# A change to a kernel

A Trainium2 kernel in raw Bass. Each change is traced through the code before it is run; then its result is given, and at the end why.

## The inputs

From the reference program:

~~~python
D_MODEL = 1024
BATCH = 1
SEQ = 512
DEPTH = 1
CHUNK = 64
N_HEADS = 8
HEAD_DIM = 64
D_ATTN = N_HEADS * HEAD_DIM
LEFT_CHUNKS = 8
BAND = (LEFT_CHUNKS + 1) * CHUNK
REL_CLIP = 128
N_REL = 2 * REL_CLIP + 1
D_CONV = D_MODEL // 2
CONV_W = 31
N_BRANCH = 2
D_IN = 2 * D_CONV + 3 * D_ATTN + N_BRANCH * D_MODEL
PEER_HEADS = 8
PEER_NKEYS = 128
PEER_N = PEER_NKEYS * PEER_NKEYS
PEER_DQ = 256
PEER_DH = PEER_DQ // 2
PEER_TOPK = 16
PEER_BLOCK = 128
EPS = 1e-6
NEG_INF = -1e30
kernel_name = 'hybrid_conv_chunkattn_peer_adaln'
_drawn_inputs = setup_inputs
def setup_inputs(seed: int = 0) -> dict:
    key = jax.random.key(seed)
    ks = jax.random.split(key, 24)
    f32 = jnp.float32
    def nrm(k, shape, scale):
        return jax.random.normal(k, shape, f32) * scale
    L, D = DEPTH, D_MODEL
    return {
        'x': nrm(ks[0], (BATCH, SEQ, D), 1.0),
        'c': nrm(ks[1], (BATCH, D), 1.0),
        'w_ada': nrm(ks[2], (L, D, 6 * D), 0.5 * D ** -0.5),
        'b_ada': nrm(ks[3], (L, 6 * D), 0.02),
        'norm1_g': 1.0 + nrm(ks[4], (L, D), 0.1),
        'norm2_g': 1.0 + nrm(ks[5], (L, D), 0.1),
        'w_in': nrm(ks[6], (L, D, D_IN), D ** -0.5),
        'conv_dw': nrm(ks[7], (L, CONV_W, D_CONV), CONV_W ** -0.5),
        'conv_b': nrm(ks[8], (L, D_CONV), 0.02),
        'conv_ln_g': 1.0 + nrm(ks[9], (L, D_CONV), 0.1),
        'conv_ln_b': nrm(ks[10], (L, D_CONV), 0.02),
        'w_conv_out': nrm(ks[11], (L, D_CONV, D), D_CONV ** -0.5),
        'q_norm_g': 1.0 + nrm(ks[12], (L, HEAD_DIM), 0.1),
        'k_norm_g': 1.0 + nrm(ks[13], (L, HEAD_DIM), 0.1),
        'rel_bias': nrm(ks[14], (L, N_HEADS, N_REL), 0.5),
        'w_attn_out': nrm(ks[15], (L, D_ATTN, D), D_ATTN ** -0.5),
        'w_out': nrm(ks[16], (L, D, D), D ** -0.5),
        'peer_wq': nrm(ks[17], (L, D, PEER_HEADS * PEER_DQ), D ** -0.5),
        'peer_keys': nrm(ks[18], (L, PEER_HEADS, 2, PEER_NKEYS, PEER_DH), PEER_DH ** -0.5),
        'peer_u': nrm(ks[19], (L, PEER_N, D), D ** -0.5),
        'peer_v': nrm(ks[20], (L, PEER_N, D), PEER_HEADS ** -0.5),
    }
def setup_inputs(seed=0):
    import zlib
    import numpy as np
    out = dict(_drawn_inputs(seed))
    spreads = {}
    factors = {'b_ada': 4.096,
     'norm1_g': 4.14,
     'norm2_g': 2.697,
     'conv_b': 8.0,
     'conv_ln_g': 4.216,
     'conv_ln_b': 23.077,
     'q_norm_g': 8.0,
     'k_norm_g': 8.0,
     'rel_bias': 4.995}
    for name, (base, spread) in spreads.items():
        noise = np.random.default_rng([zlib.crc32(name.encode()), seed]).standard_normal(out[name].shape)
        drawn = base * np.exp(spread * noise) if base else spread * noise
        out[name] = __import__('jax').numpy.asarray(drawn.astype(out[name].dtype))
    for name, factor in factors.items():
        out[name] = (out[name] * factor).astype(out[name].dtype)
    return out
~~~

## The kernel

This version passes the check below. Parts that the changes do not touch are left out, as marked.

~~~python
from contextlib import ExitStack
import numpy as np
import concourse.bass as bass
from concourse import mybir
ACT = mybir.ActivationFunctionType
ALU = mybir.AluOpType
AX = mybir.AxisListType
F32 = mybir.dt.float32
F32R = mybir.dt.float32r
U32 = mybir.dt.uint32
BF16 = mybir.dt.bfloat16
P = 128
T = 512
D = 1024
DC = D // P
TT = T // P
# ... lines 17 to 20 left out
TAPS = 31
CC = 4
PH = 8
# ... lines 24 to 27 left out
RING = 4
# ... lines 29 to 44 left out
WQ0 = WOUT0 + DC
FRONT = WQ0 + 2 * PH
SLABS = NKEY
TB = 32
SC = 5
AHEAD = (7, 11, 15)
LAG = 3
ND = T - P
DT = ND // P
GT = DT
PICKS = PH * TOPK
EARLY = 64
# ... lines 57 to 71 stand in the diff
def share(n, b):
    return range(n * b // G_UNITS, n * (b + 1) // G_UNITS)
FUSED = FRONT + EARLY
STEP0 = FUSED + 1
LAP = 4
LAPS = STEPS // LAP
PICKS_LAP = PICKS // LAPS
ROWS = 8
# ... lines 80 to 87 stand in the diff
ADA_FIRST = 2 * DC
def block_program(nc, w_front, w_ada, c_d, par_d, const_d, selt_d, x_d, toep_d, keys_d, u_d, v_d, u_rows_d, g_d, a_d, x2_d, out_d):
    ctx = ExitStack()
    with ctx:
        def sb(name, shape, dt=F32):
            return ctx.enter_context(nc.sbuf_tensor("sb_" + name, shape, dt))
        def sem(name):
            return ctx.enter_context(nc.semaphore(name))
        w_hi = sb("w_hi", [P, RING, 1024], F32R)
        w_lo = sb("w_lo", [P, RING, 1024], F32R)
        act_hi = sb("act_hi", [P, DC, T], F32R)
# ... lines 99 to 111 left out
        scr = sb("scr", [P, 13952])
        ident = const[:, 0:P]
# ... lines 114 to 119 left out
        def at(off, shape):
            n = int(np.prod(shape))
            v = scr[:, off:off + n]
            if len(shape) == 2:
                return v.rearrange("p (a b) -> p a b", b=shape[1])
            if len(shape) == 3:
                return v.rearrange("p (a b c) -> p a b c", b=shape[1], c=shape[2])
            return v
# ... lines 128 to 146 left out
        keys = at(8192, [2 * PH, NKEY])
        qf = at(10240, [2, T])
        wf = wide[:, :, :].rearrange("p a b -> p (a b)")
        def wat(off, n):
            return wf[:, off:off + n]
        sv = wat(0, 1024).rearrange("p (t c k) -> p t c k", t=TT, c=16)
        si = wat(1024, 1024).bitcast(U32).rearrange("p (t c k) -> p t c k", t=TT, c=16)
        top = wat(2048, 512).rearrange("p (t h k) -> p t h k", t=TT, h=PH)
        pos = wat(2560, 512).bitcast(U32).rearrange("p (t h k) -> p t h k", t=TT, h=PH)
        ijw = [at(o, [3, P]) for o in (12544, 11008)]
        rank = wat(3456, P).bitcast(BF16).rearrange("p (c k) -> p c k", c=2)
        ranku = wat(3712, 2 * P).bitcast(U32).rearrange("p (c k) -> p c k", c=2)
        sif = at(12928, [P]).bitcast(BF16)
        rank_eq = scr[:, 8192:8192 + 1024].bitcast(BF16)
        rank_of = scr[:, 9216:9216 + 1024].bitcast(BF16)
        mr = at(12928, [2, NKEY])
        cand = at(13184, [2, CANDS])
        cand2 = at(13440, [2, CANDS])
# ... lines 165 to 178 stand in the diff
        g_new = [tiles[s][1].rearrange("p (n b t) -> p n b t", b=4, t=TB) for s in range(2)]
        a_old = [tiles[s][2].rearrange("p (b t) -> p b t", b=4) for s in range(2)]
        cf = at(9216, [2, ND])
        rows_a = x[:, :, :].rearrange("p (s a) t -> p s (a t)", s=4)
        rows_b = wide[:, :, :].rearrange("p (s a) t -> p s (a t)", s=4)
        acc = at(10240, [1024])
        idx3 = at(13184, [2, P]).bitcast(U32)
        w3 = at(13440, [P])
        dot8 = at(13568, [2, PICKS_LAP])
        w8 = at(13584, [PICKS_LAP])
        dot_early = at(13592, [EARLY_DOTS])
        g3 = at(13696, [P])
# ... lines 191 to 199 stand in the diff
        def lap_used(lap):
            if isinstance(lap, int) and lap >= DOT_LAPS:
                return EARLY_DOTS + DOT_LAPS * (2 * PICKS_LAP) + (lap - DOT_LAPS) * PICKS_LAP
            return lap * (2 * PICKS_LAP) + EARLY_DOTS
        bank = [ctx.enter_context(nc.psum_tensor(f"bank{b}", [P, 512], F32)) for b in range(8)]
        SB = bank[0:4]
        STAT, XB = bank[1], (bank[2], bank[3])
        UB = bank[4:8]
        par_in = sem("par_in")
        ones_ok = sem("ones_ok")
# ... lines 210 to 224 left out
        w_split = sem("w_split")
# ... lines 226 to 236 left out
        a_pre = sem("a_pre")
# ... lines 238 to 272 left out
        ijt_cp = sem("ijt_cp")
        hot_ok = sem("hot_ok")
        g_ok = sem("g_ok")
        g_cp = sem("g_cp")
        ge_ok = sem("ge_ok")
# ... lines 278 to 282 left out
        x2_out = sem("x2_out")
        x2_in = sem("x2_in")
        idx_ok = sem("idx_ok")
        row_in = [sem(f"row_in{i}") for i in range(ROWS)]
        row_used = sem("row_used")
# ... lines 288 to 292 left out
        i2_ok = sem("i2_ok")
# ... lines 294 to 308 left out
        def _(sp):
# ... lines 310 to 312 left out
            def load(n, slot, src):
                if not isinstance(n, int) or n >= RING:
                    sp.wait_ge(w_split, n - RING + 1)
# ... lines 316 to 325 left out
            with sp.Fori(1, FRONT // RING) as turn:
                for slot in range(RING):
                    load(turn * RING + slot, slot, w_front[bass.ds(turn * RING + slot, 1)]).then_inc(w_in[slot], 16)
            with sp.Fori(0, EARLY // RING) as turn:
                for slot in range(RING):
                    load(turn * RING + (FRONT + slot), slot, u_d[bass.ds(turn * RING + slot, 1)]).then_inc(w_in[slot], 16)
            load(FUSED, FUSED % RING, u_d[EARLY:EARLY + 1]).then_inc(w_in[FUSED % RING], 16)
# ... lines 333 to 335 left out
            def old_g(lap, s, first=False):
                tile_free(lap, first)
                sp.dma_start(tiles[s][0], g_d[bass.ds(lap, 1)].rearrange("a p n m -> p (a n m)")).then_inc(old_in[s], 16)
# ... lines 339 to 342 left out
            def old_a(lap, s, first=False):
# ... lines 344 to 346 left out
                sp.dma_start(a_old[s], a_d[bass.ds(lap * LAP, LAP)].rearrange("a p t -> p a t")).then_inc(at_in[s], 16)
            def lap_loads(lap, s, first=False, last=False):
# ... lines 349 to 351 left out
                for k in range(LAP):
# ... lines 353 to 358 left out
                    if first and k == 0:
                        for i in range(2):
                            sp.wait_ge(gw_out[i], 16 * ND // TB // 2)
# ... lines 362 to 366 left out
                    if k == 1 and last:
                        sp.wait_ge(c_mul, 2 * LAP * (LAPS - 1))
                        sp.wait_ge(x2_out, 16)
# ... lines 370 to 382 left out
        def _(pool):
            nc.gpsimd.memset(u[:, :, 0:TAPS - 1], 0.0).then_inc(msk_ok, 1)
            for n in range(2):
                pool.wait_ge(w_round, n + 1)
                nc.gpsimd.tensor_tensor(w_lo[:, n, :], stage[:, n, :], w_hi[:, n, :].bitcast(F32),
                                        ALU.subtract).then_inc(w_split, 1)
            for m in range(DC):
                pool.wait_ge(a_hi, m + 1)
                nc.gpsimd.tensor_tensor(act_lo[:, m, :], nrm[:, NS[m % 4], :], act_hi[:, m, :].bitcast(F32),
                                        ALU.subtract).then_inc(a_lo, 1)
# ... lines 393 to 404 left out
            pool.dma_start(keys[:, :, :], keys_d).then_inc(keys_in, 16)
            def split_unit(n, slot):
                pool.wait_ge(w_round, n + 1)
                if isinstance(n, int):
                    pool.wait_ge(w_split, n)
                else:
                    pool.nop(nofuse=True)
                nc.gpsimd.tensor_tensor(w_lo[:, slot, :], stage[:, slot, :], w_hi[:, slot, :].bitcast(F32),
                                        ALU.subtract).then_inc(w_split, 1)
            for n in range(POOL_FIRST, WQ0 + 4):
# ... lines 415 to 425 stand in the diff
            def gather(slot, which, k):
                pool.indirect_dma_start(row(slot), None, v_rows_d if which else u_rows_d,
# ... lines 428 to 436 stand in the diff
                    for k in range(2):
                        pick = 2 * step_ + k + (0 if which else EARLY_DOTS)
# ... lines 439 to 448 stand in the diff
            act.wait_ge(w_in[slot], 16 * (n // RING + 1) if isinstance(n, int) else n[1])
            nn = n if isinstance(n, int) else n[0]
            if not isinstance(n, int) or n >= RING:
                act.wait_ge(w_used, nn - RING + 1)
            nc.scalar.activation(w_hi[:, slot, :], stage[:, slot, :], ACT.Copy).then_inc(w_round, 1)
        @block.scalar
        def _(act):
            act.dma_start(cond, c_d.to_broadcast([P, D])).then_inc(cond_in, 16)
            act.dma_start(par[:, :], par_d).then_inc(par_in, 16)
            act.dma_start(const[:, :], const_d).then_inc(par_in, 16)
# ... lines 459 to 483 left out
            def norm_chunk(m, done, scale, shift):
# ... lines 485 to 489 left out
                nc.scalar.activation(act_hi[:, m, :], nrm[:, NS[m % 4], :], ACT.Copy).then_inc(a_hi, 1)
# ... lines 491 to 495 left out
            def evac(n):
# ... lines 497 to 504 left out
                elif n < V0:
                    nc.scalar.activation(wide[:, n - QK0, :], pb, ACT.Copy).then_inc(qk_ok, 1)
# ... lines 507 to 513 left out
            for tt in range(TT):
# ... lines 515 to 518 left out
                nc.scalar.activation(vtok[:, tt, :], UB[tt][:, :], ACT.Copy).then_inc(v_ok, 1)
            for s in range(HEADS * TT + LAG + 1):
# ... lines 521 to 535 left out
                if 0 <= r < HEADS * TT:
# ... lines 537 to 541 left out
                    nc.scalar.activation(pt[:, h % 2, 0:q + 1, q * P:(q + 1) * P],
                                         UB[r % 2][:, 0:n].rearrange("p (b q) -> p b q", q=P),
                                         ACT.Copy).then_inc(pt_ok, 1)
                if r in (2 * TT, 4 * TT, 6 * TT):
                    pair = r // (2 * TT) - 1
                    act.wait_ge(o_ok, 2 * pair + 2)
                    nc.scalar.activation(mix_hi[:, CC + pair, :], UB[2 + pair % 2][:, :], ACT.Copy).then_inc(a_hi, 1)
                    hi += 1
            act.wait_ge(o_ok, HEADS)
            nc.scalar.activation(mix_hi[:, CC + 3, :], UB[3][:, :], ACT.Copy).then_inc(a_hi, 1)
# ... lines 552 to 555 left out
            def mix_evac(n):
                kind = MIX[n - MIX0]
                if kind[0] == "gate":
# ... lines 559 to 562 left out
                    nc.scalar.activation(gate[:, 2 * (m % 2) + br, :], UB[n % 4][:, :], ACT.Sigmoid).then_inc(sig_ok, 1)
            for n in range(MIX0, WOUT0):
# ... lines 565 to 573 left out
                if n == MIX0 + 2:
                    for i in range(CC):
# ... lines 576 to 579 left out
                        nc.scalar.activation(mix_hi[:, i, :], y[:, i, :], ACT.Copy).then_inc(a_hi, 1)
                        hi += 1
            def merged_round(m):
# ... lines 583 to 586 left out
                nc.scalar.activation(act_hi[:, m, :], wide[:, m, :], ACT.Copy).then_inc(a_hi, 1)
# ... lines 588 to 601 left out
            for m in range(DC):
                norm_chunk(m, DC, small[:, 16 + m:17 + m], mod[:, 3 * DC + m:3 * DC + m + 1])
                if m in (5, DC - 1):
                    half = int(m == DC - 1)
                    act.wait_ge(ht_ok, 4 * half + 4)
                    nc.scalar.activation(htok[:, half * 512:half * 512 + 512], XB[half][:, :], ACT.Copy).then_inc(ht_cp, 1)
            def wq_evac(c):
# ... lines 609 to 612 left out
                nc.scalar.activation(qf[:, c % 2, :], UB[n % 4][:, :], ACT.Copy).then_inc(qf_ok, 1)
            def ks_evac(c):
                act.wait_ge(ks_ok, c + 1)
                nc.scalar.activation(scores[:, :, c, :], XB[c % 2][:, :].rearrange("p (t k) -> p t k", t=TT),
                                     ACT.Copy).then_inc(sc_ok, 1)
# ... lines 618 to 623 left out
            wq_evac(2 * PH - 1)
            ks_evac(2 * PH - 2)
            ks_evac(2 * PH - 1)
            nc.scalar.activation(rank_of.rearrange("p (r c) -> p r c", c=P),
                                 iota16.rearrange("p (r o) -> p r o", o=1).to_broadcast([P, TOPK, P]),
                                 ACT.Copy).then_inc(ro_ok, 1)
            def slab(t, per, b, first=False):
                q = t * per + b
                if not first:
                    k = (b - 1) % 4
                    act.wait_ge(w_used, q + FRONT)
                    if not isinstance(q, int) or q >= 3:
                        act.wait_ge(a_out[k % 2], (t * (per // 2) + (b - 1) // 2) * 16)
                    nc.scalar.activation(ga[:, k % 2, :], UB[k][:, 0:ND], ACT.Gelu).then_inc(ge_ok, 1)
                turns = t * (per // 4) + (FRONT // RING + 1 + (b + 3) // 4)
                round_unit(act, (q + (FRONT + 3), turns * 16), (b + 3) % RING)
                if not first:
# ... lines 641 to 662 stand in the diff
                        if o == 0 and not (first and part < 2):
                            act.wait_ge(gw_out[s], it * (16 * TURN_TOKENS // TB // 2) + 16 * (part // 2))
                        act.wait_ge(g_ok, it * (TURN_TOKENS // 4) + (j + 1))
                        nc.scalar.activation(gb[:, s, :, o:o + 4], bank[j % 4][:, :].rearrange("p (t j) -> p j t", t=4),
                                             ACT.Copy).then_inc(g_cp, 1)
                        if o == TB - 4:
# ... lines 669 to 678 stand in the diff
                act.wait_ge(c_mul, idx + 1)
                act.wait_ge(w_used, unit - 3 * LAP + 1)
                nc.scalar.activation(mix_hi[:, pos % C_RING, 0:ND], cf[:, pos % 2, :], ACT.Copy).then_inc(c_hi, 1)
            def gelu_new(q, par, unit):
                act.wait_ge(w_used, unit + 1)
                nc.scalar.activation(ga[:, par, :], bank[6 + par][:, 0:ND], ACT.Gelu).then_inc(ge_ok, 1)
            def gelu_dots(lap, par):
                act.wait_ge(row_used, lap_used(lap) + (2 * PICKS_LAP - 2))
                nc.scalar.activation(g3[:, bass.ds(lap * PICKS_LAP + EARLY_DOTS, PICKS_LAP)], dot8[:, par, :], ACT.Gelu
                                     ).then_inc(g8_ok, 1)
            c_high(0, 0, STEP0)
            act.wait_ge(row_used, EARLY_DOTS)
            nc.scalar.activation(g3[:, 0:EARLY_DOTS], dot_early, ACT.Gelu).then_inc(g8_ok, AHEAD_LAPS)
            act.wait_ge(a_out[0], 16 * EARLY // 2)
            gelu_new(EARLY, 0, FUSED)
            def lap_ops(j, off, dots=True, last=False):
# ... lines 695 to 700 left out
                for k in range(LAP):
# ... lines 702 to 709 left out
                    if isinstance(lap, int) and lap == 0 and k == 0:
                        act.wait_ge(a_out[1], 16 * EARLY // 2)
# ... lines 712 to 722 left out
            for half in range(2):
                for tt in (0, 2):
                    act.wait_ge(o_sum, half * DT + tt + 1)
                    nc.scalar.activation(oend[:, tt, half * 512:half * 512 + 512], bank[half * DT + tt][:, :],
                                         ACT.Copy).then_inc(o_cp[half], 1)
        @block.vector
        def _(dve):
            count = {"step": 0}
            def link(ins):
                count["step"] += 1
                ins.then_inc(step, 1)
                dve.wait_ge(step, count["step"])
# ... lines 735 to 738 left out
            def split_unit(n, slot):
                dve.wait_ge(w_round, n + 1)
                nc.vector.tensor_tensor(w_lo[:, slot, :], stage[:, slot, :], w_hi[:, slot, :].bitcast(F32),
                                        ALU.subtract).then_inc(w_split, 1)
            lo = 0
            def lo_part(dst, src, hi_ap):
                nonlocal lo
                dve.wait_ge(a_hi, lo + 1)
                nc.vector.tensor_tensor(dst, src, hi_ap.bitcast(F32), ALU.subtract).then_inc(a_lo, 1)
# ... lines 748 to 774 left out
            def norm_scale(width):
                count["ms"] = count.get("ms", 0) + 1
                nc.vector.tensor_scalar(rstd, STAT[:, :], 1.0 / width, EPS, ALU.mult, ALU.add).then_inc(ms_ok, 1)
                dve.wait_ge(rt_ok, count["ms"])
                link(nc.vector.reciprocal(rstd, rstd))
            def normalised(first, beside):
                norm_scale(D)
                base = lo
                for m in range(DC + 2):
                    if m < DC:
# ... lines 785 to 788 left out
                        nc.vector.tensor_tensor(nrm[:, NS[m % 4], :], x[:, m, :], rstd, ALU.mult).then_inc(n_pre, 1)
# ... lines 790 to 808 left out
            def conv(first, n):
                for k in range(first, min(first + n, CC * TAPS)):
                    pair, k2 = divmod(k, 2 * TAPS)
                    w, i = k2 // 2, 2 * pair + k2 % 2
                    src, wt = u[:, i, w:w + T], col("dw", i * TAPS + w)
# ... lines 814 to 817 left out
                    else:
                        dve.wait_ge(tap_ok, k - 1)
                        ins = nc.vector.scalar_tensor_tensor(out=y[:, i, :], in0=src, scalar=wt, in1=y[:, i, :],
# ... lines 821 to 824 left out
            dve.wait_ge(w_split, 2)
            for n in range(MIX0):
# ... lines 827 to 831 left out
                if 0 <= j < QK0 and j % 2 == 1:
# ... lines 833 to 835 left out
                    nc.vector.tensor_tensor(u[:, i, TAPS - 1:], tmp[:, i % 2, :], UB[j % 4][:, :],
                                            ALU.mult).then_inc(u_ok, 1)
# ... lines 838 to 860 left out
            for s in range(HEADS * TT + 1):
                if s < HEADS * TT:
# ... lines 863 to 871 left out
                    nc.vector.tensor_scalar(small[:, 120 + s % 8:121 + s % 8], small[:, 112 + s % 8:113 + s % 8], -1.0,
                                            None, ALU.mult).then_inc(sb_ok, 1)
# ... lines 874 to 900 left out
            for i in range(CC):
                nc.vector.tensor_tensor(y[:, i, :], y[:, i, :], rstd, ALU.subtract).then_inc(y_ok, 1)
# ... lines 903 to 906 left out
            for i in range(CC):
                nc.vector.tensor_tensor(y[:, i, :], y[:, i, :], rstd, ALU.mult).then_inc(y_nrm, 1)
# ... lines 909 to 927 left out
            for n in range(WOUT0, WQ0 + 1):
# ... lines 929 to 932 left out
                if m >= 0:
                    dve.wait_ge(w_used, n)
                    nc.vector.scalar_tensor_tensor(out=x[:, m, :], in0=UB[(n - 1) % 4][:, :],
                                                   scalar=mod[:, 2 * DC + m:2 * DC + m + 1], in1=x[:, m, :],
                                                   op0=ALU.mult, op1=ALU.add).then_inc(x2_ok, 1)
# ... lines 938 to 967 left out
            def topk_pair(units):
                last = {}
                for u_, (tt, h) in enumerate(units):
                    chains = first_level(tt, h)
                    dve.wait_ge(step, max(chains.values()))
                    for a0, na, nb, off in CAND:
                        a = sv[:, tt, 2 * h, a0:a0 + na].rearrange("p (k o) -> p k o", o=1).to_broadcast([P, na, nb])
                        b = sv[:, tt, 2 * h + 1, 0:nb].rearrange("p (o k) -> p o k", o=1).to_broadcast([P, na, nb])
                        last[u_] = mark(nc.vector.tensor_tensor(cand[:, u_, off:off + na * nb].rearrange(
                            "p (a b) -> p a b", b=nb), a, b, ALU.add))
                for part in range(5):
                    for u_, (tt, h) in enumerate(units):
                        v, ix = top[:, tt, h, :], pos[:, tt, h, :]
                        dve.wait_ge(step, last[u_])
                        if part == 0:
                            ins = nc.vector.max(v[:, 0:8], cand[:, u_, :])
                        elif part == 1:
                            ins = nc.vector.max_index(ix[:, 0:8], v[:, 0:8], cand[:, u_, :])
                        elif part == 2:
                            ins = nc.vector.match_replace(cand2[:, u_, :], v[:, 0:8], cand[:, u_, :], LOWEST)
                        elif part == 3:
                            ins = nc.vector.max(v[:, 8:16], cand2[:, u_, :])
                        else:
                            ins = nc.vector.max_index(ix[:, 8:16], v[:, 8:16], cand2[:, u_, :])
                        last[u_] = mark(ins)
                dve.wait_ge(step, count["step"])
            def below_top(tt):
                link(nc.vector.tensor_copy(small[:, 80 + PH * tt:80 + PH * tt + PH], top[:, tt, :, 0]))
                nc.vector.tensor_tensor(top[:, tt, :, :], top[:, tt, :, :],
                                        small[:, 80 + PH * tt:80 + PH * tt + PH].rearrange(
                                            "p (h o) -> p h o", o=1).to_broadcast([P, PH, TOPK]), ALU.subtract
                                        ).then_inc(tk_ok, 1)
            def indices(tt, part):
# ... lines 1001 to 1034 left out
                if part == 2:
                    dve.wait_ge(te_ok, tt + 1)
                    e = top[:, tt, :, :]
                    link(nc.vector.tensor_reduce(small[:, 64:72], e, AX.X, ALU.add))
                    link(nc.vector.reciprocal(small[:, 72:80], small[:, 64:72]))
                    nc.vector.tensor_tensor(ijw[tt % 2][:, 2, :].rearrange("p (h k) -> p h k", h=PH), e,
                                            small[:, 72:80].rearrange("p (h o) -> p h o", o=1).to_broadcast(
                                                [P, PH, TOPK]), ALU.mult).then_inc(ijw_ok, 1)
                    dve.wait_ge(ijw_ok, tt + 1)
                    if tt == GT:
                        i3, j3 = ijw[tt % 2][:, 0, :], ijw[tt % 2][:, 1, :]
                        mark(nc.vector.scalar_tensor_tensor(out=idx3[:, 0, :], in0=i3, scalar=float(NKEY),
                                                            in1=j3, op0=ALU.mult, op1=ALU.add))
                        mark(nc.vector.scalar_tensor_tensor(out=idx3[:, 1, :], in0=j3, scalar=float(NKEY),
                                                            in1=i3, op0=ALU.mult, op1=ALU.add))
                        link(nc.vector.tensor_copy(w3, ijw[tt % 2][:, 2, :]))
                        nc.vector.memset(small[:, 61:62], 0.0).then_inc(idx_ok, 1)
            for h in range(PH):
# ... lines 1053 to 1093 stand in the diff
                nc.vector.tensor_tensor_reduce(row(slot), row(slot), htok[:, :], 1.0, 0.0, ALU.mult, ALU.add,
                                               out).then_inc(row_used, 1)
            def accumulate(slot, turns, seen, k):
                dve.wait_ge(row_in[slot], turns * 16)
                if seen is None:
                    dve.wait_ge(acc_zero, 1)
                else:
                    dve.wait_ge(row_used, seen)
                nc.vector.scalar_tensor_tensor(out=acc, in0=row(slot), scalar=w8[:, k:k + 1], in1=acc,
                                               op0=ALU.mult, op1=ALU.add).then_inc(row_used, 1)
            def c_product(idx, pos, a, g):
                if not isinstance(idx, int) or idx >= 2:
                    dve.wait_ge(c_lo, idx - 1)
                nc.vector.tensor_tensor(cf[:, pos % 2, :].rearrange("p (n t) -> p n t", t=TB),
                                        a.rearrange("p (n t) -> p n t", t=TB), g, ALU.mult).then_inc(c_mul, 1)
            def c_low(idx, pos):
                dve.wait_ge(c_hi, idx + 1)
                nc.vector.tensor_tensor(mix_lo[:, pos % C_RING, 0:ND], cf[:, pos % 2, :],
                                        mix_hi[:, pos % C_RING, 0:ND].bitcast(F32), ALU.subtract).then_inc(c_lo, 1)
            def old_product(idx, pos, turns, s, k):
                dve.wait_ge(old_in[s], turns * 16)
                dve.wait_ge(at_in[s], turns * 16)
                c_product(idx, pos, a_old[s][:, k, :], g_old[s][:, :, k, :])
            def new_product(idx, pos, turns, s, k, gelus):
                dve.wait_ge(new_in[s], turns * 16)
                dve.wait_ge(ge_ok, gelus)
# ... lines 1120 to 1143 stand in the diff
            c_low(0, 0)
            def lap_ops(j, off, dots=True, last=False):
                lap, s = j * 2 + off, off % 2
                turns, turns1 = j + (off // 2 + 1), j + ((off + 1) // 2 + 1)
                def split_at(c):
                    if not (last and c > 3 * LAP - 2):
                        split_unit(lap * (3 * LAP) + (STEP0 + c), (STEP0 + c) % RING)
                def add(k):
                    n = 4 * (k // 2) + 2 + k % 2 if dots else k
                    before = n - 1 if k % 2 or not dots else n - 3
                    if isinstance(lap, int) and lap == 0 and k == 0:
                        seen = None
                    elif isinstance(lap, int) and lap == DOT_LAPS and k == 0:
# ... lines 1157 to 1195 left out
            for half in range(2):
                dve.wait_ge(o_sum, half * DT + 2)
                nc.vector.tensor_copy(oend[:, 1, half * 512:half * 512 + 512], bank[half * DT + 1][:, :]).then_inc(o_cp[half], 1)
            dve.wait_ge(x2_in, 16)
            for m in range(DC):
                dve.wait_ge(t3_ok, m + 1)
                nc.vector.scalar_tensor_tensor(out=xend[:, m, :], in0=bank[(m + 6) % 8][:, :],
                                               scalar=mod[:, 5 * DC + m:5 * DC + m + 1], in1=xend[:, m, :],
                                               op0=ALU.mult, op1=ALU.add).then_inc(fin_ok, 1)
        @block.tensor
        def _(pe):
# ... lines 1207 to 1221 left out
            def unit(n):
                pe.wait_ge(w_split, n + 1)
                if n >= 4:
                    pe.wait_ge(*sums_read(n - 4))
                product(UB[n % 4][:, :], n % RING, range(DC), act_hi, act_lo).then_inc(w_used, 1)
            def pair_chunk(n, dc, first_lo):
                pe.wait_ge(a_lo, first_lo + dc + 1)
                w = slice(dc * P, (dc + 1) * P)
                for j in (n, n + 1):
                    if dc == 0:
                        pe.wait_ge(w_split, j + 1)
# ... lines 1233 to 1258 left out
            pe.wait_ge(w_split, MIX0)
# ... lines 1260 to 1321 left out
            def mix_unit(n):
# ... lines 1323 to 1329 left out
                pe.wait_ge(w_split, n + 1)
# ... lines 1331 to 1336 left out
                product(XB[m % 2][:, :], n % RING, range(CC, 2 * CC), mix_hi, mix_lo).then_inc(w_used, 1)
# ... lines 1338 to 1363 left out
            for m in range(DC + 2):
                if m < DC:
                    pe.wait_ge(a_pre, DC + m + 1)
                    nc.tensor.transpose(XB[m // 4][:, m % 4 * P:(m % 4 + 1) * P], nrm[:, NS[m % 4], GT * P:(GT + 1) * P],
                                        ident).then_inc(ht_ok, 1)
                if m >= 2:
                    pair_chunk(WQ0, m - 2, h2_lo)
            pe.wait_ge(keys_in, 16)
            key_scores(0)
            for c in range(2, 2 * PH):
                unit(WQ0 + c)
                key_scores(c - 1)
            key_scores(2 * PH - 1)
            pe.wait_ge(sc_ok, 2 * PH)
            def slab(t, per, b):
                q = t * per + b
                pe.wait_ge(w_split, q + (FRONT + 1))
                if isinstance(q, int) and q < 4:
                    pe.wait_ge(*sums_read(FRONT - 4 + q))
                else:
                    pe.wait_ge(ge_ok, q - 3)
                product(UB[b % 4][:, 0:ND], b % RING, range(DC), act_hi[:, :, 0:ND], act_lo[:, :, 0:ND]
# ... lines 1386 to 1415 stand in the diff
                            pe.wait_ge(g_cp, it * (TURN_TOKENS // 4) + (j - 3))
                        if t % HB == 0:
                            pe.wait_ge(hot_ok, it * (4 * TURN_BATCHES) + 4 * (n + 1))
                        for m in range(3):
                            last = nc.tensor.matmul(bank[j % 4][:, (t % 4) * P:(t % 4 + 1) * P],
                                                    hot_i[:, n % 2, t % HB // 2, :, t % 2],
                                                    hot_w[:, n % 2, m, t % HB // 2, :, t % 2],
# ... lines 1423 to 1432 stand in the diff
                pe.wait_ge(w_split, n + 1)
                pe.wait_ge(ge_ok, gelus)
                product(bank[6 + par][:, 0:ND], slot, range(DC), act_hi[:, :, 0:ND], act_lo[:, :, 0:ND]).then_inc(w_used, 1)
            def v_slab(n, slot, idx, c, first=False, final=False):
                pe.wait_ge(w_split, n + 1)
                pe.wait_ge(c_lo, idx + 1)
                for half in range(2):
                    w = slice(half * 512, half * 512 + 512)
                    for tt in range(DT):
                        out, t = bank[half * DT + tt][:, :], slice(tt * P, (tt + 1) * P)
                        nc.tensor.matmul(out, mix_hi[:, c, t], w_hi[:, slot, w], start=first, stop=False)
# ... lines 1444 to 1450 left out
            pe.wait_ge(g_cp, ND // 4)
# ... lines 1452 to 1466 left out
            pe.wait_ge(row_used, 2 * PICKS)
            for m in range(DC):
                pe.wait_ge(o_cp[m // 4], DT)
# ... lines 1470 to 1472 left out
                nc.tensor.transpose(out[:, ND:T], acc[:, m * P:(m + 1) * P], ident).then_inc(t3_ok, 1)
# ... lines 1474 to 1532 left out
~~~

## The check

Each version is built for the chip and then run in the instruction-level simulator with its race detector on. The run must end, and the outputs must be finite and agree with the reference within bounds. A version can fail by a data race, a semaphore race, a deadlock, NaN or inf, wrong values, a read of memory that it has not written, or a refusal by the build. The simulator fills memory that was never written with NaN and refuses most reads of bytes that still belong to an earlier tile. The race detector takes semaphore waits and drains, with what follows from them, as order. Queue order serves between TensorE's matmuls and transposes, except in the row-tile case below; on another engine it does not order a compute instruction's write after an earlier compute instruction's read, whatever the distance. It also counts as data races, when nothing orders them, two engines on one PSUM bank and 32-partition quadrant, reads included; two matmuls from different row tiles of one tiling mode into one bank and quadrant; and two Pool instructions in which different Q7 cores both read or both write the same 16 partitions, the cores being counted from each operand's start partition. A wait on an engine's compute instruction covers its earlier compute instructions. Most reads of SBUF or PSUM bytes last written under another tensor's name are refused, padding included.

## Change 1, to the kernel above

~~~diff
--- before.py
+++ after.py
@@ -57,15 +57,17 @@
 STEPS = SLABS - EARLY
 CAND = ((0, 1, 16, 0), (1, 3, 8, 16), (4, 12, 4, 40))
 CANDS = 88
-EXP_SLABS = {5: (0, 1, 2), 18: (3,)}
-LIST_SLABS = (10, 12)
-G_FIRST = 24
+EXP_SLAB = 15
+POOL_SLABS = 16
+LIST_SLAB = 17
+LIST_UNIT = 4
+PART_UNITS = (3, 5, 7)
+G_FIRST = 20
 G_UNITS = 12
 TURN_TOKENS = 4 * TB
 G_TURNS = ND // TURN_TOKENS
 G_LAST = G_FIRST + G_TURNS * G_UNITS
-POOL_FIRST, POOL_LAST = WQ0 + 2, FRONT + G_FIRST + 2
-LATE_LIST = DT - 1
+POOL_FIRST, POOL_LAST = WQ0 + 2, FRONT + POOL_SLABS
 assert G_LAST <= EARLY - 4 and G_FIRST % RING == 0
 HB = 8
 TURN_BATCHES = TURN_TOKENS // HB
@@ -80,8 +82,8 @@
 AHEAD_LAPS = 1
 EARLY_DOTS = AHEAD_LAPS * PICKS_LAP
 DOT_LAPS = LAPS - AHEAD_LAPS
-TURN_DOTS = 0
-LATE_DOTS = EARLY_DOTS - TURN_DOTS * G_TURNS
+assert TURN_TOKENS == P and G_FIRST + 2 == POOL_SLABS + 6
+EARLY_ROWS = (1, 2, 3)
 assert DOT_LAPS % 2 == 1
 C_RING = 8
 ADA = 6 * DC
@@ -165,14 +167,15 @@
         ranks = wat(3072, 3 * P).rearrange("p (c k) -> p c k", c=3)
         rstart, rstart2 = wat(3584, P), wat(3968, P)
         gb = at(0, [2, NKEY, TB])
-        hot_i = scr[:, 8192:9216].bitcast(BF16).rearrange("p (s a i b) -> p s a i b", s=2, a=HB // 2, b=2)
-        hot_j = wat(3072, 1024).bitcast(BF16).rearrange("p (s a i b) -> p s a i b", s=2, a=HB // 2, b=2)
-        hot_w = wat(0, 3072).bitcast(BF16).rearrange("p (s m a i b) -> p s m a i b", s=2, m=3, a=HB // 2, b=2)
-        iota2 = scr[:, 9216:9344].bitcast(BF16).rearrange("p (o i b) -> p o i b", o=1, b=2)
-        bw = scr[:, 9344:9920].bitcast(BF16).rearrange("p (m t) -> p m t", m=3)
+        xf = x[:, :, :].rearrange("p a b -> p (a b)")
+        hot_i = wat(0, 1024).bitcast(BF16).rearrange("p (s a i b) -> p s a i b", s=2, a=HB // 2, b=2)
+        hot_j = xf[:, 3072:4096].bitcast(BF16).rearrange("p (s a i b) -> p s a i b", s=2, a=HB // 2, b=2)
+        hot_w = xf[:, 0:3072].bitcast(BF16).rearrange("p (s m a i b) -> p s m a i b", s=2, m=3, a=HB // 2, b=2)
+        iota2 = at(13824, [P]).bitcast(BF16).rearrange("p (o i b) -> p o i b", o=1, b=2)
+        bw = scr[:, 12992:13184].bitcast(BF16).rearrange("p (m t) -> p m t", m=3)
         ijb = scr[:, 10240:10624].bitcast(BF16).rearrange("p (m t) -> p m t", m=2)
         wt = at(10624, [ND])
-        wrest = at(11392, [ND])
+        wrest = at(11392, [P])
         ga = at(11776, [2, ND])
         tiles = [[at((3 * s + k) * 4 * ND, [4 * ND]) for k in range(3)] for s in range(2)]
         g_old = [tiles[s][0].rearrange("p (n b t) -> p n b t", b=4, t=TB) for s in range(2)]
@@ -191,9 +194,11 @@
         xend = at(0, [DC, T])
         oend = at(3 * 4 * ND, [DT, 1024])
         def row(slot):
-            return rows_a[:, slot, :] if slot < 4 else rows_b[:, slot - 4, :]
+            return rows_b[:, slot, :] if slot < 4 else rows_a[:, slot - 4, :]
+        def early_fills(slot):
+            return sum(EARLY_ROWS[g % 3] == slot for g in range(EARLY_DOTS))
         def lap_row(lap, n):
-            turns = n // ROWS + 1 + (EARLY_DOTS // 4 if n % ROWS < 4 else 0)
+            turns = n // ROWS + 1 + early_fills(n % ROWS)
             if isinstance(lap, int) and lap >= DOT_LAPS:
                 return n % ROWS, DOT_LAPS * (2 * PICKS_LAP // ROWS) + (lap - DOT_LAPS) * (PICKS_LAP // ROWS) + turns
             return n % ROWS, lap * (2 * PICKS_LAP // ROWS) + turns
@@ -415,11 +420,9 @@
                 split_unit(n, n % RING)
             pool.wait_ge(a_pre, 2 * DC)
             pool.dma_start(x2_d.rearrange("c p t -> p c t"), x[:, :, :]).then_inc(x2_out, 16)
-            with pool.Fori(WQ0 // RING + 1, (FRONT + G_FIRST) // RING) as turn:
+            with pool.Fori(WQ0 // RING + 1, POOL_LAST // RING) as turn:
                 for slot in range(RING):
                     split_unit(turn * RING + slot, slot)
-            for n in range(FRONT + G_FIRST, POOL_LAST):
-                split_unit(n, n % RING)
             pool.wait_ge(x2_out, 16)
             pool.wait_ge(idx_ok, 1)
             v_rows_d = v_d.rearrange("j i d -> (j i) d")
@@ -428,9 +431,9 @@
                                         bass.IndirectOffsetOnAxis(ap=idx3[:, which, k:k + 1], axis=0)
                                         ).then_inc(row_in[slot], 16)
             for g in range(EARLY_DOTS):
-                if g >= 4:
-                    pool.wait_ge(row_used, g - 3)
-                gather(g % 4, 0, g)
+                if g >= 3:
+                    pool.wait_ge(row_used, g - 2)
+                gather(EARLY_ROWS[g % 3], 0, g)
             n = 0
             for step_ in range(STEPS):
                 for which in range(2):
@@ -439,10 +442,10 @@
                         if pick < PICKS:
                             if n >= ROWS:
                                 pool.wait_ge(row_used, EARLY_DOTS + n - ROWS + 1)
-                            elif n < 4:
-                                pool.wait_ge(row_used, EARLY_DOTS + n - 3)
-                            elif n == 4:
+                            elif n == 0:
                                 pool.wait_ge(g_ok, ND // 4)
+                            elif n == 1:
+                                pool.wait_ge(row_used, EARLY_DOTS)
                             gather(n % ROWS, which, pick)
                             n += 1
         def round_unit(act, n, slot):
@@ -641,22 +644,24 @@
                     act.wait_ge(ge_ok, q)
                     src, dst = ga[:, k % 2, :], a_d[bass.ds(q - 1, 1)].rearrange("a p t -> p (a t)")
                     act.dma_start(dst, src).then_inc(a_out[k % 2], 16)
-            def list_copies(tt):
+            def list_copies(tt, pos):
                 act.wait_ge(ijt_ok, tt + 1)
                 for c in range(3):
                     dst = wt[:, tt * P:(tt + 1) * P] if c == 2 else ijb[:, c, tt * P:(tt + 1) * P]
-                    nc.scalar.activation(dst, XB[tt % 2][:, c * P:(c + 1) * P], ACT.Copy).then_inc(ijt_cp, 1)
+                    nc.scalar.activation(dst, UB[pos][:, c * P:(c + 1) * P], ACT.Copy).then_inc(ijt_cp, 1)
             for q in range(G_FIRST):
                 slab(0, 4, q, q == 0)
-                for tt in EXP_SLABS.get(q, ()):
+                for tt in range(TT if q == EXP_SLAB else 0):
                     act.wait_ge(tk_ok, tt + 1)
                     v = top[:, tt, :, :].rearrange("p h k -> p (h k)")
                     nc.scalar.activation(v, v, ACT.Exp).then_inc(te_ok, 1)
-                if q - 1 in LIST_SLABS:
-                    list_copies(LIST_SLABS.index(q - 1))
+                if q - 1 == LIST_SLAB:
+                    list_copies(0, (LIST_SLAB + 2) % 4)
             def g_turn(it, first):
                 for b in range(G_UNITS):
                     slab(it, G_UNITS, G_FIRST + b)
+                    if b == LIST_UNIT + 1 and it + 1 < DT:
+                        list_copies(it + 1, (LIST_UNIT + 2) % 4)
                     for j in [2 * n + k for n in share(TURN_BATCHES, b) for k in range(2)]:
                         part, o = divmod(4 * j, TB)
                         s = part % 2
@@ -669,10 +674,8 @@
                             act.wait_ge(g_cp, it * (TURN_TOKENS // 4) + (j + 1))
                             act.dma_start(g_d[:, :, bass.ds(it * (TURN_TOKENS // TB) + part, 1), :].rearrange("a p n m -> p a (n m)"),
                                           gb[:, s, :, :].rearrange("p (a b) t -> p a (b t)", b=4)).then_inc(gw_out[s], 16)
-            g_turn(0, True)
-            list_copies(LATE_LIST)
-            with act.Fori(1, G_TURNS) as it:
-                g_turn(it, False)
+            for it in range(G_TURNS):
+                g_turn(it, it == 0)
             for q in range(G_LAST, EARLY + 1):
                 slab(0, 4, q)
             def c_high(idx, pos, unit):
@@ -1053,41 +1056,38 @@
                 topk_pair([(0, h), (1, h)])
                 if h % 2:
                     topk_pair([(2, h - 1), (2, h)])
-            for tt in range(3):
+            for h in range(0, PH, 2):
+                topk_pair([(GT, h), (GT, h + 1)])
+            for tt in range(TT):
                 below_top(tt)
             dve.wait_ge(ro_ok, 1)
+            dve.wait_ge(w_split, POOL_LAST)
             for tt in range(2):
                 for part in range(3):
+                    n = POOL_LAST + 3 * tt + part
+                    split_unit(n, n % RING)
                     indices(tt, part)
-            for h in range(0, PH, 2):
-                topk_pair([(GT, h), (GT, h + 1)])
-            below_top(GT)
-            for tt in range(2, TT):
-                for part in range(3):
-                    indices(tt, part)
-            def weight_parts(t0, t1):
-                t = slice(t0 * P, t1 * P)
-                link(nc.vector.tensor_copy(bw[:, 0, t], wt[:, t]))
-                link(nc.vector.tensor_tensor(wrest[:, t], wt[:, t], bw[:, 0, t], ALU.subtract))
-                link(nc.vector.tensor_copy(bw[:, 1, t], wrest[:, t]))
-                link(nc.vector.tensor_tensor(bw[:, 2, t], wrest[:, t], bw[:, 1, t], ALU.subtract))
-            dve.wait_ge(ijt_cp, 3 * LATE_LIST)
+            def weight_parts(tt):
+                dve.wait_ge(ijt_cp, 3 * tt + 3)
+                t = wt[:, tt * P:(tt + 1) * P]
+                link(nc.vector.tensor_copy(bw[:, 0, :], t))
+                link(nc.vector.tensor_tensor(wrest, t, bw[:, 0, :], ALU.subtract))
+                link(nc.vector.tensor_copy(bw[:, 1, :], wrest))
+                link(nc.vector.tensor_tensor(bw[:, 2, :], wrest, bw[:, 1, :], ALU.subtract))
             link(nc.vector.tensor_copy(iota2, iota.rearrange("p (o i b) -> p o i b", o=1, b=1).to_broadcast([P, 1, P, 2])))
-            weight_parts(0, LATE_LIST)
-            dve.wait_ge(w_split, POOL_LAST)
             def hot_batch(it, n, first):
                 s = n % 2
                 if not (first and n < 2):
                     dve.wait_ge(g_ok, it * (TURN_TOKENS // 4) + 2 * (n - 1))
-                def of_batch(v):
-                    return v[:, bass.ds(it * TURN_TOKENS + n * HB, HB)].rearrange(
+                def of_batch(v, first_token):
+                    return v[:, first_token + n * HB:first_token + (n + 1) * HB].rearrange(
                         "p (a o b) -> p a o b", o=1, b=2).to_broadcast([P, HB // 2, P, 2])
                 every = iota2.to_broadcast([P, HB // 2, P, 2])
-                nc.vector.tensor_tensor(hot_j[:, s, :, :, :], every, of_batch(ijb[:, 1, :]), ALU.is_equal).then_inc(i2_ok, 1)
-                nc.vector.tensor_tensor(hot_i[:, s, :, :, :], every, of_batch(ijb[:, 0, :]), ALU.is_equal).then_inc(hot_ok, 1)
+                nc.vector.tensor_tensor(hot_j[:, s, :, :, :], every, of_batch(ijb[:, 1, :], it * TURN_TOKENS), ALU.is_equal).then_inc(i2_ok, 1)
+                nc.vector.tensor_tensor(hot_i[:, s, :, :, :], every, of_batch(ijb[:, 0, :], it * TURN_TOKENS), ALU.is_equal).then_inc(hot_ok, 1)
                 dve.wait_ge(i2_ok, it * TURN_BATCHES + (n + 1))
                 for m in range(3):
-                    nc.vector.tensor_tensor(hot_w[:, s, m, :, :, :], hot_j[:, s, :, :, :], of_batch(bw[:, m, :]), ALU.mult
+                    nc.vector.tensor_tensor(hot_w[:, s, m, :, :, :], hot_j[:, s, :, :, :], of_batch(bw[:, m, :], 0), ALU.mult
                                             ).then_inc(hot_ok, 1)
             def dot(slot, turns, out):
                 dve.wait_ge(row_in[slot], turns * 16)
@@ -1120,24 +1120,20 @@
                 c_product(idx, pos, ga[:, k % 2, :], g_new[s][:, :, k, :])
             dve.wait_ge(ht_cp, 2)
             def early_dot(g):
-                dot(g % 4, g // 4 + 1, dot_early[:, g:g + 1])
+                dot(EARLY_ROWS[g % 3], g // 3 + 1, dot_early[:, g:g + 1])
             def g_turn(it, first):
+                weight_parts(it)
                 for b in range(G_UNITS):
                     split_unit(it * G_UNITS + (FRONT + G_FIRST + b + 2), (b + 2) % RING)
                     for n in share(TURN_BATCHES, b):
                         hot_batch(it, n, first)
-                    for g in share(TURN_DOTS, b):
-                        early_dot(TURN_DOTS * it + g)
-            late_turn = LATE_LIST * P // TURN_TOKENS
+                    if b in PART_UNITS and it + 2 < TT:
+                        indices(it + 2, PART_UNITS.index(b))
             for it in range(G_TURNS):
-                if it == late_turn:
-                    dve.wait_ge(ijt_cp, 3 * DT)
-                    weight_parts(LATE_LIST, DT)
                 g_turn(it, it == 0)
             for b in range(EARLY - G_LAST):
                 split_unit(FRONT + G_LAST + b + 2, (b + 2) % RING)
-                for g in range(LATE_DOTS * b // (EARLY - G_LAST), LATE_DOTS * (b + 1) // (EARLY - G_LAST)):
-                    early_dot(TURN_DOTS * G_TURNS + g)
+                early_dot(b)
             nc.vector.memset(acc, 0.0).then_inc(acc_zero, 1)
             split_unit(FUSED + 2, (FUSED + 2) % RING)
             old_product(0, 0, 1, 0, 0)
@@ -1386,30 +1382,28 @@
                         ).then_inc(w_used, 1)
             for q in range(4):
                 slab(0, 4, q)
-            def lists(tt):
+            def lists(tt, q):
                 pe.wait_ge(ijw_ok, tt + 1)
-                if tt == LATE_LIST:
-                    pe.wait_ge(g_cp, TURN_TOKENS // 4)
+                pe.wait_ge(ge_ok, q - 1)
                 for c in range(3):
-                    last = nc.tensor.transpose(XB[tt % 2][:, c * P:(c + 1) * P], ijw[tt % 2][:, c, :], ident)
+                    last = nc.tensor.transpose(UB[(q + 2) % 4][:, c * P:(c + 1) * P], ijw[tt % 2][:, c, :], ident)
                 last.then_inc(ijt_ok, 1)
-            with pe.Fori(1, LIST_SLABS[0] // 4) as turn:
+            with pe.Fori(1, LIST_SLAB // 4) as turn:
                 for b in range(4):
                     slab(turn, 4, b)
-            listed = (LIST_SLABS[-1] // 4 + 1) * 4
-            for q in range(LIST_SLABS[0] // 4 * 4, listed):
+            for q in range(LIST_SLAB // 4 * 4, G_FIRST):
+                if q == LIST_SLAB + 2:
+                    pe.wait_ge(ijt_cp, 3)
                 slab(0, 4, q)
-                if q in LIST_SLABS:
-                    lists(LIST_SLABS.index(q))
-            with pe.Fori(listed // 4, G_FIRST // 4) as turn:
-                for b in range(4):
-                    slab(turn, 4, b)
-            pe.wait_ge(ijt_cp, 3 * LATE_LIST)
+                if q == LIST_SLAB:
+                    lists(0, q)
             def g_turn(it, first):
                 for b in range(G_UNITS):
+                    if b == LIST_UNIT + 2 and it + 1 < DT:
+                        pe.wait_ge(ijt_cp, 3 * it + 6)
                     slab(it, G_UNITS, G_FIRST + b)
-                    if b == 0 and not first:
-                        pe.wait_ge(ijt_cp, 3 * DT)
+                    if b == LIST_UNIT and it + 1 < DT:
+                        lists(it + 1, it * G_UNITS + G_FIRST + b)
                     for t in [n * HB + k for n in share(TURN_BATCHES, b) for k in range(HB)]:
                         j, n = t // 4, t // HB
                         if t % 4 == 0 and not (first and j < 4):
@@ -1423,10 +1417,8 @@
                                                     start=(m == 0), stop=(m == 2))
                         if t % 4 == 3:
                             last.then_inc(g_ok, 1)
-            g_turn(0, True)
-            lists(LATE_LIST)
-            with pe.Fori(1, G_TURNS) as it:
-                g_turn(it, False)
+            for it in range(G_TURNS):
+                g_turn(it, it == 0)
             for q in range(G_LAST, EARLY):
                 slab(0, 4, q)
             def new_slab(n, slot, par, gelus):
~~~

### Trace

1. Hunks in diff order.
 - Constants: one exp slab (15), one list slab (17), `LIST_UNIT = 4`, `PART_UNITS = (3, 5, 7)`, `G_FIRST` 24 to 20, `POOL_LAST` now FRONT+16. `EARLY_ROWS = (1, 2, 3)` appears.
 - Buffers: `hot_i` moves to `wat(0, 1024)`, `hot_j` and `hot_w` into `x`, `iota2` to scr 13824. `bw` shrinks to 3 x 128 bf16 at scr 12992, and `wrest` shrinks to 128 floats.
 - `row`: slots 0-3 are now `wide`, 4-7 are `x`. `lap_row` counts early fills.
 - Pool: splits end at FRONT+16, the early gathers use three slots, and the first lap gathers get new waits on `g_ok` and `row_used`.
 - ACT: `list_copies` reads a `UB` bank, all exps come at slab 15, and the G turns become a Python loop.
 - DVE: all top-k first, then splits FRONT+16..21, one before each part of `indices(0)` and `indices(1)`. `weight_parts(tt)` runs once a turn, and `indices(2)` and `indices(3)` sit inside turns 0 and 1.
 - PE: `lists` transposes into `UB[(q + 2) % 4]`, with `ijt_cp` waits before that bank's next slab.

2. Derived numbers: T = 512, P = 128, so ND = 384, DT = GT = 3, TURN_TOKENS = 128, G_TURNS = 3, TURN_BATCHES = 16, G_LAST = 20 + 36 = 56. The assertion 56 <= 60 holds, 20 % 4 is 0, and 20 + 2 = 16 + 6. EARLY - G_LAST is 8, so `early_dot(b)` for b = 0..7 matches 8 early dots if PICKS_LAP is 8 (128 picks over 64/4 = 16 laps). That closes.

3. scr ranges, in floats: `iota2` 13824..13952 ends exactly at the tensor's end, and `g3` ends at 13824. `bw` 12992..13184 sits between `sif` (ends 12992) and `idx3` (starts 13184). It overlaps `mr`, whose top-k work is over before the turns. `ijw[0]` is 12544..12928 and `ijw[1]` 11008..11392; `wt` ends at 11008 and `wrest` is 11392..11520. No live overlap appears.

4. Deadlock around slab 15-18? DVE waits `w_split` >= FRONT+16. Pool's last split needs `w_round` FRONT+16, which ACT gives at slab 12. ACT at slab 15 rounds FRONT+18 first, then waits for `tk_ok`, which DVE gives before that wait. DVE's split of FRONT+18 precedes `indices(0, 2)` and needs the rounding ACT did before the exps. FRONT+19..21 need ACT slabs 16..18. PE's `lists(0)` after slab 17 needs `ijw_ok` 1, already given by `indices(0, 2)`. The chain advances.

5. List banks. At q = 17, `lists` writes `UB[3]`, which held slab 15. `pe.wait_ge(ge_ok, q - 1)` is 16, so the gelus of slabs 0..15 are complete. Slab 19, the next into `UB[3]`, waits `ijt_cp` 3. In turn 0, b = 4, q = 24: the bank is `UB[2]`, which held slab 22, and `ge_ok` 23 covers it. Slab 26 (b = 6) waits `ijt_cp` 6. ACT copies at b = 5 from `(4 + 2) % 4 = 2`. Turn 1 shifts by 12, a multiple of 4. These close.

6. `ijw` reuse. `indices(2)` writes `ijw[0]` in turn 0. `weight_parts(0)` waited `ijt_cp` 3, after PE's reads of it. `indices(3)` writes `ijw[1]` in turn 1, after `weight_parts(1)` waited 6. Closed.

7. Early gathers write `wide` floats 1024..4096, where `si`, `top`, `pos` and the rank scratch lie. Pool waits `idx_ok` 1, signalled at the end of `indices(3, 2)` in turn 1, b = 7, so those tables are finished. Slot 0 (`hot_i`) and slots 4-7 (`hot_w`, `hot_j`) are filled only after `pool.wait_ge(g_ok, ND // 4)` = 96, when all G matmuls have run. Closed.

8. Who last used `x` before `hot_j` and `hot_w` are written? `pool.dma_start(x2_d.rearrange(...), x[:, :, :]).then_inc(x2_out, 16)` reads all of it. Formerly the Pool gathers overwrote `x` after `pool.wait_ge(x2_out, 16)`. Now DVE overwrites it in `hot_batch(0, 0)`. The printed DVE waits before that are `w_split` POOL_LAST, `ro_ok`, `te_ok`, `ijw_ok` and `ijt_cp`. Pool's splits up to POOL_LAST are issued after the DMA but before Pool's wait on it, so `w_split` says nothing about its completion. By the Trainium skill, a DMA's data has moved only when its semaphore reaches the full 16. The printed `x2_out` waits are SP's (last lap) and Pool's. Some DVE lines are left out, so a wait there cannot be excluded. On the printed lines this is an unordered DMA read against a DVE write.

9. Does the reuse of the single-turn `bw` have an order? Formerly `weight_parts(t0, t1)` wrote disjoint columns for each call. Now each turn writes the same 128 columns.
 - Turn 0: `weight_parts(0)` writes `bw[:, 0..2, :]`. `share(16, 11)` is range(14, 16), so batches 14 and 15 run in the last unit. They read `bw` through `of_batch(bw[:, m, :], 0)`, batch 15 at columns 120..127, with three `.then_inc(hot_ok, 1)`.
 - Turn 1 begins at once with `weight_parts(1)`: `dve.wait_ge(ijt_cp, 6)`, then `nc.vector.tensor_copy(bw[:, 0, :], t)`.

10. Could that wait cover the reads? The sixth `ijt_cp` increment comes from ACT's `list_copies(1)` at b = 5 of turn 0, after PE's `lists(1)` at b = 4. At that point PE is only known to have consumed the batches of units 0-4, range(0, 6) in all. Nothing about batch 15 is implied.
 - The wait in batch 15, `g_ok` >= 2 * 14 = 28, covers matmuls of batches up to 13.
 - Its other wait, `i2_ok` 16, precedes the three `hot_w` multiplies.
 - The `link` wait on `step` comes after the `bw[:, 0, :]` copy.
 - No split stands between, since `split_unit` of turn 1 follows `weight_parts`.
 So the copy writes `bw[:, 0, 120:128]` with no wait on the read by batch 15, m = 0. Batch 14's read of columns 112..119 is likewise uncovered, because nothing waits on `hot_ok` or on `g_ok` 30 and above. Both instructions are on VectorE, where queue order does not order a write after an earlier read. Turn 2 repeats this. These lines are all printed.

11. `iota2` and `wrest` for contrast: `iota2` is written once. `wrest` is rewritten by `weight_parts(1)` after its earlier reads were linked. `hot_j`, `hot_i` and `hot_w` alternate halves under `g_ok` waits, at turn 1 also: n = 0 waits 32 - 2 = 30, batch 14's end. Those close, which leaves `bw` alone without such a wait among the DVE buffers.

12. Weighing: the `bw` write-after-read stands on printed lines on every schedule. The `x` overwrite before `x2_out` is met earlier in the program, and holds unless an unprinted DVE line waits. Both are data races. Deadlock, bank reuse and space closed. The forecast is a data race.

Verdict before the run: it fails with a data race (chance of passing: 5 in 100).

### Result

The version failed with a data race.

~~~text
RaceCondition: Single-core race (core 0)
WRITE(sb_x) without proper synchronization with prior op READ(sb_x) that updates x2_out to 16, but this WRITE only waited on x2_out >= 0. The prior op is SDMA packets on SWDGE queue 0 (qPoolDynamic) engines 0,1,2,3,4,5,6,7,8,9,10,11,12,13,14,15 (#41 on engine 0).
Prior Instruction I-669 :  PL DMACopy wait:S[a_pre]>=16 out=[dt.float32@x2_scratch_set:[[512, 128], [65536, 8], [1, 512]]] in=[dt.float32@sb_x_set:[[4096, 128], [512, 8], [1, 512]]] queue=qPoolDynamic mode=Copy oob_is_err=True cce_op=AluOpType.bypass single_packet=False ant_dge_precooked=False  update:S[x2_out]+=16
Current Instruction I-5930 : DVE TensorTensor out=[dt.bfloat16@sb_x_set+6144:[[8192, 128], [1, 1024]]] in=[dt.bfloat16@sb_scr_set+27648:[[27904, 128], [0, 4], [1, 256]], dt.bfloat16@sb_scr_set+20864:[[27904, 128], [2, 4], [0, 128], [1, 2]]] op=AluOpType.is_equal  update:S[i2_ok]++1
~~~

## Trying a fix

Step 8 found this: I-669 is Pool's DMA of `x` to `x2_d`, and I-5930 is the first `hot_j` write, waiting on x2_out >= 0. Step 10's race on `bw` is mended too: before turns 1 and 2 rewrite it, `hot_ok` must reach 64 and 128, four per batch.

~~~diff
--- before.py
+++ after.py
@@ -1070,4 +1070,6 @@
             def weight_parts(tt):
                 dve.wait_ge(ijt_cp, 3 * tt + 3)
+                if tt:
+                    dve.wait_ge(hot_ok, 4 * TURN_BATCHES * tt)
                 t = wt[:, tt * P:(tt + 1) * P]
                 link(nc.vector.tensor_copy(bw[:, 0, :], t))
@@ -1076,4 +1078,5 @@
                 link(nc.vector.tensor_tensor(bw[:, 2, :], wrest, bw[:, 1, :], ALU.subtract))
             link(nc.vector.tensor_copy(iota2, iota.rearrange("p (o i b) -> p o i b", o=1, b=1).to_broadcast([P, 1, P, 2])))
+            dve.wait_ge(x2_out, 16)
             def hot_batch(it, n, first):
                 s = n % 2
~~~

The DVE now waits for all 16 increments before it writes `hot_j` or `hot_w`, and for the last `hot_w` multiply before `bw` is rewritten. The DMA depends only on earlier work, and the DVE itself gives every counted `hot_ok`, so neither wait should deadlock. No space changes. The risk left is a second fault in the unprinted parts of `indices`, which now runs inside the turns, or in the moved buffers. Chance of passing: 77 in 100.

The patched version failed with a data race.

~~~text
RaceCondition: Single-core race (core 0)
WRITE(sb_scr) without proper synchronization with prior op READ(sb_scr) which is DVE instruction #1215, but this WRITE is only synchronized with DVE instructions through #1213.
Prior Instruction I-5967 : DVE TensorTensor wait:S[i2_ok]>=5 out=[dt.bfloat16@sb_x_set:[[8192, 128], [1, 1024]]] in=[dt.bfloat16@sb_x_set+6144:[[8192, 128], [1, 1024]], dt.bfloat16@sb_scr_set+26016:[[27904, 128], [2, 4], [0, 128], [1, 2]]] op=AluOpType.mult  update:S[hot_ok]++1
Current Instruction I-5973 : DVE TensorCopy out=[dt.bfloat16@sb_scr_set+25856:[[27904, 128], [1, 8], [8, 32]]] in=[dt.uint32@sb_wide_set+1536:[[4096, 128], [1, 256]]]  update:S[step]++1
~~~

### A second try, on top of the first

The run no longer reports the `x` race, so another fault hidden behind it shows. The prior op is batch 4 of turn 0 reading `bw` at bf16 offset 26016, float 13008. The current op is a DVE copy into `sif`, 256 bf16 from offset 25856, which are floats 12928..13056. It is I-5973, likely in `indices(2, 0)`. Step 3 ends `sif` at 12992, but `at(12928, [P])` takes 128 floats before the bitcast. The change put `bw` at 12992..13184, so 64 floats coincide, and `indices` now runs inside turns 0 and 1. A wait alone would let `sif` overwrite weights that later batches read, so `bw` needs its own bytes. The shrunken `wrest` ends at 11520 and `ga` starts at 11776. `bw` needs 192 floats, so 11520..11712 holds it.

~~~diff
--- before.py
+++ after.py
@@ -173,5 +173,5 @@
         hot_w = xf[:, 0:3072].bitcast(BF16).rearrange("p (s m a i b) -> p s m a i b", s=2, m=3, a=HB // 2, b=2)
         iota2 = at(13824, [P]).bitcast(BF16).rearrange("p (o i b) -> p o i b", o=1, b=2)
-        bw = scr[:, 12992:13184].bitcast(BF16).rearrange("p (m t) -> p m t", m=3)
+        bw = scr[:, 11520:11712].bitcast(BF16).rearrange("p (m t) -> p m t", m=3)
         ijb = scr[:, 10240:10624].bitcast(BF16).rearrange("p (m t) -> p m t", m=2)
         wt = at(10624, [ND])
~~~

The new range lies in the part of the old `wrest` that the change freed, clear of `wrest`, `ga`, `ijw`, `wt` and `acc`, so `sif` and the weights no longer share bytes. Both waits of the first try stay. The old `wrest` was written only after every `indices` call, so an unprinted scratch there is possible but no printed name points to one. Another fault later in the turns is the larger risk. Chance of passing: 77 in 100.

The patched version passed the check.

The run bears out both causes, though `indices(2, 0)` as the writer stays a guess at left-out lines; the patched version was not run on a chip. It cures the `x` race and the `sif` overlap. No run tested the `hot_ok` wait alone, but the printed lines need an order there. It gives up the overlap of the first one-hot batches with an unfinished DMA. The layout of the change stays, with `bw` moved.

## Why change 1 failed

The deciding rule for `x` is in the Trainium skill's DMA page: only the full 16 means that the transfer is done. In the earlier kernel `hot_j` lay in `wide` and `hot_w` too, and the gathers into `x` came after Pool's wait on `x2_out`.

For `bw` the rule is one of lifetimes: a bitcast changes how bytes are read, not how many a buffer takes, and buffers that are live together need separate bytes. The earlier kernel had `bw` at 9344..9920, clear of `sif`, and ran every `indices` call before `weight_parts`.

Both hazards exist on a chip too. A late DMA would store one-hot data in the scratch later used for the output; whether it is ever that late is not run. The write to `sif` would replace weights that later batches multiply by, whatever the timing.

The trace in hindsight. The forecast was right. Step 8 decided it; the first result settles its doubt about unprinted DVE waits: none is there before `hot_j` is written.

Step 3, "`sif` (ends 12992)", is false, and with it "No live overlap appears" and step 12's claim that space closed. The second run showed it.

Step 8's list of printed DVE waits leaves out `ht_cp` and the splits' `w_round`; neither covers the transfer. Step 10, "Batch 14's read of columns 112..119 is likewise uncovered", is false: batch 15's wait `i2_ok` 16 covers it. Batch 15's read of `bw` at m = 0 stays uncovered without a further wait; the `link` after the first copy covers m = 1 and 2.

That write-after-read was never reported by a run, as the first try mended it together with `x`.

To carry over. When a change moves a compute engine's working tile into a buffer that a DMA reads out, check that its first write is ordered after that DMA's full completion count, for example by its own wait or by a wait on something that another engine does after waiting for that count. A wait on later compute instructions of the issuing engine, with no drain between, does not by itself cover the transfer; it does if that engine waited for the count before them, itself or through another engine. Where the change also interleaves phases, recount each scratch range in bytes before its bitcast.
